# A change to a kernel

A Trainium2 kernel in Tile. Each change is traced through the code before it is run; then its result is given, and at the end why.

## The inputs

From the reference program:

~~~python
D_MODEL = 1024
BATCH = 1
SEQ = 512
DEPTH = 2
HEAD_DIM = 64
N_SB_HEADS = 12
SB_WIDTH = N_SB_HEADS * HEAD_DIM
N_MEM_HEADS = 4
MEM_WIDTH = N_MEM_HEADS * HEAD_DIM
MEM_TOKENS = 256
MIX_WIDTH = SB_WIDTH + MEM_WIDTH
POOL_WINDOWS = (2, 4, 8, 16)
N_POOL_GROUPS = len(POOL_WINDOWS)
POOL_WIDTH = SB_WIDTH
POOL_GROUP = POOL_WIDTH // N_POOL_GROUPS
D_FF = -(-8 * D_MODEL // (3 * 256)) * 256
SB_BLOCK = 128
N_A_LAYERS = DEPTH // 2
N_B_LAYERS = DEPTH - N_A_LAYERS
EPS = 1e-6
kernel_name = "yoco_pool_stickbreak_hybrid"
_drawn_inputs = setup_inputs
def setup_inputs(seed: int = 0) -> dict:
    key = jax.random.key(seed)
    ks = jax.random.split(key, 24)
    f32 = jnp.float32
    out_gain = (2.0 * DEPTH) ** -0.5
    def w(k, shape, fan_in, gain=1.0):
        return jax.random.normal(k, shape, f32) * (gain * fan_in ** -0.5)
    def g(k, shape):
        return 1.0 + 0.05 * jax.random.normal(k, shape, f32)
    na, nb = N_A_LAYERS, N_B_LAYERS
    return {
        "x": jax.random.normal(ks[0], (BATCH, SEQ, D_MODEL), f32),
        "mem": jax.random.normal(ks[1], (BATCH, MEM_TOKENS, D_MODEL), f32),
        "mem_norm": g(ks[2], (D_MODEL,)),
        "a_norm_mix": g(ks[3], (na, D_MODEL)),
        "a_w_in": w(ks[4], (na, D_MODEL, MIX_WIDTH), D_MODEL),
        "a_w_group": w(ks[5], (na, N_POOL_GROUPS, POOL_GROUP, POOL_GROUP), POOL_GROUP),
        "a_scale": g(ks[6], (na, POOL_WIDTH)),
        "a_w_mem_kv": w(ks[7], (na, D_MODEL, 2 * MEM_WIDTH), D_MODEL),
        "a_w_out": w(ks[8], (na, MIX_WIDTH, D_MODEL), MIX_WIDTH, out_gain),
        "a_norm_ffn": g(ks[9], (na, D_MODEL)),
        "a_w_gu": w(ks[10], (na, D_MODEL, 2 * D_FF), D_MODEL),
        "a_w_down": w(ks[11], (na, D_FF, D_MODEL), D_FF, out_gain),
        "kv_norm": g(ks[12], (D_MODEL,)),
        "w_kv": w(ks[13], (D_MODEL, 2 * SB_WIDTH), D_MODEL),
        "b_norm_mix": g(ks[14], (nb, D_MODEL)),
        "b_w_q": w(ks[15], (nb, D_MODEL, MIX_WIDTH), D_MODEL),
        "b_w_mem_kv": w(ks[16], (nb, D_MODEL, 2 * MEM_WIDTH), D_MODEL),
        "b_w_out": w(ks[17], (nb, MIX_WIDTH, D_MODEL), MIX_WIDTH, out_gain),
        "b_norm_ffn": g(ks[18], (nb, D_MODEL)),
        "b_w_gu": w(ks[19], (nb, D_MODEL, 2 * D_FF), D_MODEL),
        "b_w_down": w(ks[20], (nb, D_FF, D_MODEL), D_FF, out_gain),
        "final_norm": g(ks[21], (D_MODEL,)),
    }
def setup_inputs(seed=0):
    import zlib
    import numpy as np
    out = dict(_drawn_inputs(seed))
    spreads = {}
    factors = {'mem_norm': 8.0,
     'a_norm_mix': 3.14,
     'a_scale': 2.838,
     'a_norm_ffn': 2.81,
     'kv_norm': 4.167,
     'b_norm_mix': 8.0,
     'b_norm_ffn': 3.206}
    for name, (base, spread) in spreads.items():
        noise = np.random.default_rng([zlib.crc32(name.encode()), seed]).standard_normal(out[name].shape)
        drawn = base * np.exp(spread * noise) if base else spread * noise
        out[name] = __import__('jax').numpy.asarray(drawn.astype(out[name].dtype))
    for name, factor in factors.items():
        out[name] = (out[name] * factor).astype(out[name].dtype)
    return out
~~~

## The kernel

This version passes the check below. Parts that the changes do not touch are left out, as marked.

~~~python
from contextlib import ExitStack
import numpy as np
import concourse.bass as bass
import concourse.tile as tile
from concourse import mybir
from concourse.masks import make_identity
from concourse._compat import with_exitstack
F32 = mybir.dt.float32
F32R = mybir.dt.float32r
AF = mybir.ActivationFunctionType
ALU = mybir.AluOpType
AX = mybir.AxisListType
PSUM = bass.MemoryType.PSUM
P = 128
S = 512
D = 1024
KD = D // P
# ... lines 18 to 44 stand in the diff
QKV_GROUPS = [
    [("q", 6), ("q", 7)],
    [("k", 0), ("q", 0), ("k", 1), ("q", 1)],
    [("k", 2), ("q", 2), ("k", 3), ("q", 3)],
# ... lines 49 to 56 stand in the diff
        nc = self.nc
# ... lines 58 to 64 stand in the diff
        nc.scalar.dma_start(self.gains, a["gains"])
        self.ident = self.const.tile([P, P], F32, name="ident")
        make_identity(nc, self.ident)
        self.ones = self.const.tile([P, 1], F32, name="ones")
# ... lines 69 to 74 stand in the diff
        tag = TAG_OF[name]
        return self.tp.tile([P, cols], dtype, tag=tag, name=name, bufs=SLOTS[tag])
    def small(self, name, cols):
        return self.tp.tile([P, 4], F32, tag=name, name=name, bufs=4)[:, :cols]
    def ps(self, name, tag="at"):
        return self.pp.tile([P, S], F32, tag=tag, name=name, bufs=NACC if tag == "acc" else 8 - NACC)
    def any_ps(self, name):
        self.turn = (self.turn + 1) % 8
        return self.ps(name, "acc" if self.turn < NACC else "at")
    def gain(self, g, k):
# ... lines 85 to 103 stand in the diff
        else:
            for c0, c1, g in gains:
                nc.scalar.activation(wh[:, c0:c1], w[:, c0:c1], AF.Copy, scale=self.gain(g, k))
                nc.vector.scalar_tensor_tensor(
                    out=wl[:, c0:c1], in0=w[:, c0:c1], scalar=self.gain(g, k),
                    in1=wh.bitcast(F32)[:, c0:c1], op0=ALU.mult, op1=ALU.subtract)
        return wh, wl
    def split(self, src, name="sp"):
        cols = src.shape[-1]
        h = self.t(name + "h", F32R, cols)
        lo = self.t(name + "l", F32R, cols)
        self.nc.scalar.copy(h, src)
        self.nc.vector.tensor_tensor(out=lo, in0=src, in1=h.bitcast(F32), op=ALU.subtract)
        return h, lo
    def mm3(self, ps, wh, wl, xh, xl, first, last):
        mm = self.nc.tensor.matmul
        mm(ps, wh, xh, start=first, stop=False)
        mm(ps, wh, xl, start=False, stop=False)
        mm(ps, wl, xh, start=False, stop=last)
# ... lines 123 to 167 stand in the diff
            yield ps
    def xr(self, k):
        return self.xh[k], self.xl[k]
# ... lines 171 to 186 stand in the diff
                    u1 = self.t("u1")
# ... lines 188 to 244 stand in the diff
        nc.vector.scalar_tensor_tensor(
            out=v[:, :, 64:128], in0=src, scalar=rs, in1=v.bitcast(F32)[:, :, 0:64], op0=ALU.mult, op1=ALU.subtract)
        return v
    def transpose_block(self, blocks, q0):
        nc = self.nc
        tp = self.ps("tp")
        for i, blk in enumerate(blocks):
            nc.tensor.transpose(tp[:, i * P:(i + 1) * P], blk, self.ident)
        return self.split(tp[:, :len(blocks) * P], "at")
    def finish_head(self, av, o, r):
# ... lines 255 to 261 stand in the diff
        z = self.ps("zm")
        for i in range(2):
            t = 2 * pr + i
            nc.tensor.matmul(z[:, i * M:(i + 1) * M], qs[:, t * P:(t + 1) * P], kh, start=True, stop=False)
# ... lines 266 to 283 stand in the diff
        d0 = qb * P
        z = self.ps("zs")
        q = qs[:, d0:end]
# ... lines 287 to 294 stand in the diff
                                channel_multiplier=1, compare_op=ALU.is_gt, fill=0.0)
        it = self.t("it")
        nc.vector.tensor_tensor_scan(out=it[:, :end][:, ::-1], data0=nb[:, :end][:, ::-1],
                                     data1=nb[:, :end][:, ::-1], initial=1.0, op0=ALU.mult, op1=ALU.bypass)
        nc.vector.tensor_tensor(out=be[:, :end - 1], in0=be[:, :end - 1], in1=it[:, 1:end], op=ALU.mult)
        return be
    def heads(self, nh, nu, lag, ready, weights, nkb, blocks, v, vready, done):
        wts, avs, ats = {}, {}, {}
        q = []
        def weigh(h, i):
            while not ready(h):
                yield
            wts[h, i] = weights(h, i)
        def turn(h, kb):
            ats[h, kb] = self.transpose_block(blocks(wts, h, kb), kb)
        def apply(h, kb):
# ... lines 311 to 322 left out
        for s in range(total):
# ... lines 324 to 334 left out
            yield
def weave(main, *sides, n=1.0):
    last, due = None, 0.0
    for last in main:
        due += n
        while due >= 1.0:
            due -= 1.0
            for side in sides:
                if next(side, 0) != 0:
                    break
    return last
def drain(g):
    for _ in g:
        pass
@with_exitstack
def trunk_kernel(ctx: ExitStack, tc: tile.TileContext, a, out):
# ... lines 351 to 377 stand in the diff
            if h % 2 == 0:
                o[h // 2] = net.t("om")
            net.finish_head(av, o[h // 2], (h % 2) * 64)
            if h % 2:
# ... lines 382 to 441 stand in the diff
                    net.mm3(ps[o], wh[:, b], wl[:, b], ph[3 * sg + i], pl[3 * sg + i],
                            i == ins[o][0], i == ins[o][-1])
            yield
        for o in range(3):
            n = 3 * sg + o
            h, lo = net.t("mixh", F32R), net.t("mixl", F32R)
            nc.scalar.activation(h, ps[o], AF.Copy, scale=net.ascale(n))
            nc.vector.scalar_tensor_tensor(out=lo, in0=ps[o], scalar=net.ascale(n), in1=h.bitcast(F32),
# ... lines 450 to 464 stand in the diff
        h, lo = net.split(m2, "mem")
        for i in range(2):
            b = slice(i * M, (i + 1) * M)
# ... lines 468 to 497 stand in the diff
            n = 4 * ng + i
            x[n] = net.old_x(n, ps[i])
            net.new_x(n, x[n])
            net.stat_add(st, x[n], nc.gpsimd)
    st = net.ffn("a", G_AFFN, x, st)
    qst, kst = [None] * 16, [None] * 12
    qm = [None] * 4
    box = {}
    vt = {}
# ... lines 507 to 543 stand in the diff
        def done(h, av):
            if h % 2 == 0:
                o[h // 2] = net.t("ob")
            net.finish_head(av, o[h // 2], (h % 2) * 64)
            if h % 2:
# ... lines 549 to 572 stand in the diff
            n = 4 * ng + i
            x[n] = net.old_x(n, ps[i])
            net.new_x(n, x[n])
            net.stat_add(st, x[n], nc.gpsimd)
    net.ffn("b", G_BFFN, x, st, final=True)
def _feature_major(x):
    x = np.asarray(x)[0]
    return np.ascontiguousarray(x.T.reshape(-1, P, x.shape[0]).transpose(1, 0, 2))
def _chunks(bricks, cb=2):
    b = np.stack(bricks)
    n, p, c = b.shape
    return np.ascontiguousarray(b.reshape(n // cb, cb, p, c).transpose(0, 2, 1, 3))
def _rows(w, k):
    return w[k * P:(k + 1) * P]
def _by_k(w, cols, ks=None):
    ks = range(w.shape[0] // P) if ks is None else ks
    return [_rows(w, k)[:, cols] for k in ks]
def kernel(**inputs):
# ... lines 591 to 593 left out
    arr = {"x": _feature_major(w["x"]), "mem": _feature_major(w["mem"])}
    gains = [w["mem_norm"], w["a_norm_mix"][0], w["a_norm_ffn"][0], w["kv_norm"], w["b_norm_mix"][0],
             w["b_norm_ffn"][0], w["final_norm"], w["a_scale"][0]]
    arr["gains"] = np.ascontiguousarray(np.concatenate([g.reshape(-1, P).T for g in gains], axis=1))
    halves = [slice(0, 512), slice(512, 1024)]
    cols = [np.concatenate([np.arange(n * P, (n + 1) * P) for n in ns]) for ns in IN_GROUPS]
    arr["a_in"] = _chunks([b for c in cols for b in _by_k(w["a_w_in"][0], c)])
    arr["a_out"] = _chunks([b for c in halves for b in _by_k(w["a_w_out"][0], c, A_ORDER)])
    arr["b_out"] = _chunks([b for c in halves for b in _by_k(w["b_w_out"][0], c, B_ORDER)])
    for l in "ab":
        arr[f"{l}_mem"] = _chunks(_by_k(w[f"{l}_w_mem_kv"][0], slice(0, 512)))
        gu, dn = w[f"{l}_w_gu"][0], w[f"{l}_w_down"][0]
        bl = []
        for j in range(0, NJ, 2):
            cols = np.concatenate([np.arange(c, c + P) for c in (j * P, FF + j * P, (j + 1) * P, FF + (j + 1) * P)])
# ... lines 609 to 628 stand in the diff
    for k, v in arr.items():
# ... lines 630 to 636 stand in the diff
    return np.ascontiguousarray(y.transpose(1, 0, 2).reshape(D, S).T)[None]
~~~

## The check

Each version is built for the chip and then run in the instruction-level simulator with its race detector on. The run must end, and the outputs must be finite and agree with the reference within bounds. A version can fail by a data race, a semaphore race, a deadlock, NaN or inf, wrong values, a read of memory that it has not written, or a refusal by the build. The simulator fills memory that was never written with NaN and refuses most reads of bytes that still belong to an earlier tile. Tile gives a tile its slot at its first write; tiles of one tag take their slots in the order in which the code first writes them, while other ready work may be reordered; a deadlock over slots is found when the kernel is built.

## Change 1, to the kernel above

~~~diff
--- before.py
+++ after.py
@@ -18,27 +18,32 @@
 M = 256
 FF = 2816
 NJ = FF // P
-PARTS = [(0, 8), (8, 16), (16, 22)]
+PARTS = {
+    "a": [((0, 8), [(0, 8)]), ((8, 16), [(8, 16)]), ((16, 22), [(16, 22)])],
+    "b": [((0, 8), [(0, 8)]), ((8, 16), [(8, 16)]), ((16, 22), [(16, 18)])],
+}
+LAST = (18, 22)
 EPS = 1e-6
 SCALE = 0.125
 G_MEM, G_AMIX, G_AFFN, G_KV, G_BMIX, G_BFFN, G_FIN = range(7)
 WINDOWS = (2, 4, 8, 16)
-IN_GROUPS = [(3, 4, 5, 6), (0, 1, 2, 7)]
-A_ORDER = (3, 4, 5, 6, 0, 1, 2, 7)
+IN_GROUPS = [(6, 7, 4, 5), (0, 1, 2, 3)]
+A_ORDER = (0, 1, 2, 3, 4, 5, 6, 7)
 B_ORDER = (6, 7, 0, 1, 2, 3, 4, 5)
 NRAW = 4
-SLOTS = {"xs": 16, "hm": 22, "kq": 16, "wt": 8, "nb": 4, "at": 4, "ev": 4, "ss": 2, "rb": 3}
+SLOTS = {"xs": 16, "hm": 16, "kq": 8, "v": 8, "k2": 6, "hl": 2, "wt": 8, "nb": 3, "at": 4, "ev": 3, "ss": 1, "rb": 3}
 TAG_OF = {}
 for _tag, _names in {
     "xs": "xh xl",
-    "hm": "hh hl mixh mixl memh meml khl v4",
-    "kq": "xin x qs kh kl pph ppl",
-    "wt": "pt be u s pf sg",
+    "hm": "hh hl mixh mixl memh meml v4_a_mem",
+    "kq": "xin qs khl_a_mem",
+    "v": "vs khl_b_mem v4_b_mem",
+    "wt": "pt be u s pf sg xg",
     "nb": "nb it g1 u1 sq bc o",
-    "at": "ath atl",
+    "at": "ath atl sql",
     "ev": "tb kf om ob qf qkf memraw",
     "ss": "ssq",
-    "rb": "rb",
+    "rb": "rb ssm",
 }.items():
     for _n in _names.split():
         TAG_OF[_n] = _tag
@@ -49,8 +54,41 @@
     [("k", 4), ("q", 4), ("k", 5), ("q", 5)],
 ]
 NACC = 4
-RA = (1.0, 1.0, 1.0)
-B_PLAN = [(("g", 0), 0), (("g", 1), 1), (("v", 0), 1), (("g", 2), 1.4), (("g", 3), 1.4), (("v", 1), 1)]
+AHEAD = 2
+WARM = 20
+RA = (0.16, 0.92, 1.0, 1.0)
+RB = 1.0
+LAG_M = 4
+LAG_S = 5
+A_ATT = 1.41
+B_PLAN = [(('g', 0), 0), (('g', 1), 0.88), (('v', 0), 0.6), (('g', 2), 1.28), (('v', 1), 0.6), (('g', 3), 1.71), (('v', 2), 1.05)]
+def _plan():
+    k8 = list(range(KD))
+    def ffn(l, g):
+        out = []
+        for (j0, j1), downs in PARTS[l]:
+            for _ in range(j0, j1, 2):
+                out.append((f"{l}_gu", k8, [(0, 512, g)]))
+            for d0, d1 in downs:
+                out += [(f"{l}_down", list(range(d0, d1)), None)] * 2
+        if l == "b":
+            out.append(("b_last", list(range(*LAST)) * 2, None))
+        return out
+    def qk(gi):
+        return f"b_qk{gi}", k8, [(i * P, (i + 1) * P, G_KV if t == "k" else G_BMIX)
+                                 for i, (t, _) in enumerate(QKV_GROUPS[gi])]
+    plan = []
+    for l in "ab":
+        plan += [("a_in", k8, [(0, 512, G_AMIX)]), (f"{l}_mem", k8, [(0, 512, G_MEM)])]
+    plan += [("a_group", list(range(6)), None)]
+    plan += [("a_out", k8, None)] * 2
+    plan += ffn("a", G_AFFN)
+    for (t, i), _ in B_PLAN:
+        plan.append((f"b_v{i}", k8, [(0, 256, G_KV)]) if t == "v" else qk(i))
+    plan += [("b_out", k8, None)] * 2
+    plan += ffn("b", G_BFFN)
+    return plan
+PLAN = _plan()
 class Net:
     def __init__(self, ctx, tc, a, out):
         self.ctx, self.tc, self.nc, self.a, self.out = ctx, tc, tc.nc, a, out
@@ -58,7 +96,6 @@
         self.const = ctx.enter_context(tc.tile_pool(name="const", bufs=1))
         self.wp = ctx.enter_context(tc.tile_pool(name="wp", bufs=4))
         self.tp = ctx.enter_context(tc.tile_pool(name="tp", bufs=1))
-        self.vp = ctx.enter_context(tc.tile_pool(name="vp", bufs=4))
         self.pp = ctx.enter_context(tc.tile_pool(name="pp", bufs=1, space=PSUM))
         self.turn = 0
         self.gains = self.const.tile([P, 7 * KD + 6], F32, name="gains")
@@ -69,6 +106,10 @@
         nc.gpsimd.memset(self.ones, 1.0)
         self.mhalf = self.const.tile([P, 4], F32, name="mhalf")
         nc.gpsimd.memset(self.mhalf, -0.5)
+        warm = self.ps("warm")
+        for i in range(WARM):
+            nc.tensor.transpose(warm[:, (i % 4) * P:(i % 4 + 1) * P], self.ident, self.ident)
+        self.feed, self.ahead = self.bricks(), []
         self.xh = [None] * KD
         self.xl = [None] * KD
     def t(self, name, dtype=F32, cols=S):
@@ -85,19 +126,41 @@
         return self.gains[:, g * KD + k:g * KD + k + 1]
     def ascale(self, n):
         return self.gains[:, 7 * KD + n:7 * KD + n + 1]
-    def stream(self, name):
-        w = self.a[name]
-        nch, _, cb, cols = w.shape
-        for c in range(nch):
-            t = self.wp.tile([P, cb, cols], F32, tag="wraw", name=f"wr_{name}_{c}", bufs=NRAW)
-            self.nc.sync.dma_start(t, w[c])
-            for b in range(cb):
-                yield t[:, b, :]
-    def wsplit(self, w, k, gains=None):
+    def bricks(self):
+        at, chunk = {}, {}
+        for name, ks, gains in PLAN:
+            w = self.a[name]
+            _, _, cb, cols = w.shape
+            for k in ks:
+                i = at.get(name, 0)
+                at[name] = i + 1
+                c, b = divmod(i, cb)
+                if b == 0:
+                    t = self.wp.tile([P, cb, cols], F32, tag="wraw", name=f"wr_{name}_{c}", bufs=NRAW)
+                    if i == 0 and name == "a_in":
+                        for j in range(cb):
+                            self.nc.sync.dma_start(t[:, j, :], w[c, :, j, :])
+                    else:
+                        self.nc.sync.dma_start(t, w[c])
+                    chunk[name] = t
+                yield name, self.wsplit(chunk[name][:, b, :], k, gains, name == "b_last")
+    def next_brick(self, name):
+        while len(self.ahead) <= AHEAD:
+            nxt = next(self.feed, None)
+            if nxt is None:
+                break
+            self.ahead.append(nxt)
+        got, parts = self.ahead.pop(0)
+        assert got == name
+        return parts
+    def wsplit(self, w, k, gains=None, stays=False):
         nc = self.nc
         cols = w.shape[-1]
-        wh = self.wp.tile([P, cols], F32R, tag="wh", name="wh", bufs=4)
-        wl = self.wp.tile([P, cols], F32R, tag="wl", name="wl", bufs=4)
+        if stays:
+            wh, wl = self.t("xh", F32R), self.t("xl", F32R)
+        else:
+            wh = self.wp.tile([P, cols], F32R, tag="wh", name="wh", bufs=4)
+            wl = self.wp.tile([P, cols], F32R, tag="wl", name="wl", bufs=4)
         if gains is None:
             nc.scalar.copy(wh, w)
             nc.vector.tensor_tensor(out=wl, in0=w, in1=wh.bitcast(F32), op=ALU.subtract)
@@ -123,45 +186,62 @@
     def stat_add(self, st, src, eng):
         nc = self.nc
         first = "acc" not in st
-        sq = self.t("ssq" if first else "sq", F32, src.shape[-1])
+        sq = self.t(("ssq" if src.shape[-1] == S else "ssm") if first else "sq", F32, src.shape[-1])
         nc.scalar.activation(sq, src, AF.Square)
         if first:
             st["acc"] = sq
         else:
             eng.tensor_tensor(out=st["acc"], in0=st["acc"], in1=sq, op=ALU.add)
-    def stat_end(self, st):
-        nc = self.nc
-        acc = st["acc"]
-        width = acc.shape[-1]
+    def stat_rs(self, st, more=()):
+        nc = self.nc
+        sums = [st["acc"], *more]
+        width = sums[0].shape[-1]
         nt = width // P
         ps = self.ps("ps_ss")
-        for t in range(nt):
-            nc.tensor.matmul(ps[:, t:t + 1], acc[:, t * P:(t + 1) * P], self.ones, start=True, stop=True)
+        for i, acc in enumerate(sums):
+            for t in range(nt):
+                nc.tensor.matmul(ps[:, t:t + 1], acc[:, t * P:(t + 1) * P], self.ones, start=i == 0 and t == 0,
+                                 stop=i == len(sums) - 1 and t == nt - 1)
         var = self.small("var", nt)
         nc.vector.tensor_scalar(out=var, in0=ps[:, :nt], scalar1=1.0 / D, scalar2=EPS, op0=ALU.mult, op1=ALU.add)
         rs = self.small("rs", nt)
         nc.gpsimd.tensor_tensor(out=rs, in0=var, in1=self.mhalf[:, :nt], op=ALU.pow)
         bc = self.t("bc", F32, width)
         nc.vector.tensor_copy(bc.rearrange("p (t f) -> p t f", t=nt), rs.unsqueeze(2).broadcast_to([P, nt, P]))
+        st["bc"] = bc
+        return rs
+    def stat_rb(self, st, in_psum=False):
+        nc = self.nc
+        bc = st["bc"]
+        width = bc.shape[-1]
         pb = self.ps("ps_bc")
-        for t in range(nt):
+        for t in range(width // P):
             nc.tensor.transpose(pb[:, t * P:(t + 1) * P], bc[:, t * P:(t + 1) * P], self.ident)
+        if in_psum:
+            return pb[:, :width]
         rb = self.t("rb", F32, width)
         nc.scalar.copy(rb, pb[:, :width])
-        return rs, rb
+        return rb
+    def scales(self, rs):
+        sp, sn = self.small("sp", 4), self.small("sn", 4)
+        self.nc.vector.tensor_scalar(out=sp, in0=rs, scalar1=SCALE, scalar2=None, op0=ALU.mult)
+        self.nc.vector.tensor_scalar(out=sn, in0=rs, scalar1=-SCALE, scalar2=None, op0=ALU.mult)
+        return sp, sn
     def new_x(self, n, src):
         self.xh[n], self.xl[n] = self.split(src, "x")
     def old_x(self, n, src):
         nc = self.nc
-        x = self.t("x")
+        if n % 2 == 0:
+            self.xpair = self.tp.tile([P, 2, S], F32, tag="k2", name="x", bufs=SLOTS["k2"])
+        x = self.xpair[:, n % 2, :]
         nc.vector.tensor_tensor(out=x, in0=src, in1=self.xh[n].bitcast(F32), op=ALU.add)
         nc.vector.tensor_tensor(out=x, in0=x, in1=self.xl[n].bitcast(F32), op=ALU.add)
         return x
-    def gemm(self, bricks, ks, rhs, nb, gains=None, alone=False):
+    def gemm(self, name, ks, rhs, nb, alone=False):
         ps = [self.any_ps("acc") if alone else self.ps("acc", "acc") for _ in range(nb)]
         for i, k in enumerate(ks):
-            wh, wl = self.wsplit(next(bricks), k, gains)
             xh, xl = rhs(k)
+            wh, wl = self.next_brick(name)
             for n in range(nb):
                 b = slice(n * P, (n + 1) * P)
                 self.mm3(ps[n], wh[:, b], wl[:, b], xh, xl, i == 0, i == len(ks) - 1)
@@ -171,16 +251,15 @@
     def ffn(self, name, gidx, x, st, final=False):
         nc = self.nc
         rb = None
-        gu = self.stream(f"{name}_gu")
-        dn = self.stream(f"{name}_down")
         nst = {}
-        for pi, (j0, j1) in enumerate(PARTS):
-            end = pi == len(PARTS) - 1
-            hs = []
+        hs = {}
+        for pi, ((j0, j1), downs) in enumerate(PARTS[name]):
             for j in range(j0, j1, 2):
-                for ps in self.gemm(gu, range(KD), self.xr, 4, [(0, 512, gidx)], True):
-                    if rb is None:
-                        rb = self.stat_end(st)[1]
+                for k, ps in enumerate(self.gemm(f"{name}_gu", range(KD), self.xr, 4, True)):
+                    if rb is None and k == 3:
+                        self.stat_rs(st)
+                    if rb is None and k == 6:
+                        rb = self.stat_rb(st)
                 for i in range(2):
                     g1 = self.t("g1")
                     nc.vector.tensor_tensor(out=g1, in0=ps[2 * i], in1=rb, op=ALU.mult)
@@ -188,57 +267,95 @@
                     nc.vector.tensor_tensor(out=u1, in0=ps[2 * i + 1], in1=rb, op=ALU.mult)
                     sg = self.t("sg")
                     nc.scalar.activation(sg, g1, AF.Sigmoid)
-                    nc.gpsimd.tensor_tensor(out=u1, in0=g1, in1=u1, op=ALU.mult)
+                    nc.vector.tensor_tensor(out=u1, in0=g1, in1=u1, op=ALU.mult)
                     nc.vector.tensor_tensor(out=u1, in0=u1, in1=sg, op=ALU.mult)
-                    hs.append(self.split(u1, "h"))
-            for ng in range(2):
-                for ps in self.gemm(dn, range(j1 - j0), lambda k: hs[k], 4, None, True):
-                    pass
-                for i in range(4):
-                    n = 4 * ng + i
-                    nc.vector.tensor_tensor(out=x[n], in0=ps[i], in1=x[n], op=ALU.add)
-                    if end:
-                        if not final:
+                    hs[j + i] = self.split(u1, "h")
+            for d0, d1 in downs:
+                end = d1 == NJ
+                for ng in range(2):
+                    for ps in self.gemm(f"{name}_down", range(d0, d1), lambda k: hs[k], 4, True):
+                        pass
+                    for i in range(4):
+                        n = 4 * ng + i
+                        nc.vector.tensor_tensor(out=x[n], in0=ps[i], in1=x[n], op=ALU.add)
+                        if end:
                             self.new_x(n, x[n])
-                        self.stat_add(nst, x[n], nc.vector if final else nc.gpsimd)
+                            self.stat_add(nst, x[n], nc.vector)
         if final:
-            rb = self.stat_end(nst)[1]
+            self.finish(hs, x)
+        return nst
+    def finish(self, hs, x):
+        nc = self.nc
+        ks = range(*LAST)
+        w = [[self.next_brick("b_last") for _ in ks] for _ in range(2)]
+        def scaled(tok, st):
+            xg = []
             for n in range(KD):
-                o = self.t("o")
-                nc.vector.scalar_tensor_tensor(
-                    out=o, in0=x[n], scalar=self.gain(G_FIN, n), in1=rb, op0=ALU.mult, op1=ALU.mult)
-                nc.sync.dma_start(self.out[:, n, :], o)
-        return nst
-    def stack_q(self, qf):
-        nc = self.nc
+                if n % 2 == 0:
+                    xg.append(self.t("xg").rearrange("p (i t) -> p i t", i=2))
+                nc.scalar.activation(xg[-1][:, n % 2, :], x[n][:, tok], AF.Copy, scale=self.gain(G_FIN, n))
+            rb = self.stat_rb(st, True)
+            for n in range(KD):
+                o = xg[n // 2]
+                nc.vector.tensor_tensor(out=o[:, n % 2, :], in0=o[:, n % 2, :], in1=rb, op=ALU.mult)
+                if n % 2:
+                    nc.sync.dma_start(self.out[:, n - 1:n + 1, tok], o)
+                    yield
+        done = iter(())
+        for th in range(2):
+            tok = slice(th * M, (th + 1) * M)
+            st, tail = {}, []
+            for n in range(KD):
+                ps = self.any_ps("last")[:, :M]
+                b = slice((n % 4) * P, (n % 4 + 1) * P)
+                for i, k in enumerate(ks):
+                    wh, wl = w[n // 4][i]
+                    self.mm3(ps, wh[:, b], wl[:, b], hs[k][0][:, tok], hs[k][1][:, tok], i == 0, i == len(ks) - 1)
+                xn = x[n][:, tok]
+                nc.vector.tensor_tensor(out=xn, in0=ps, in1=xn, op=ALU.add)
+                if n < KD - 3:
+                    self.stat_add(st, xn, nc.vector)
+                else:
+                    sq = self.t("sql", F32, M)
+                    nc.scalar.activation(sq, xn, AF.Square)
+                    tail.append(sq)
+                if n > 1:
+                    next(done, None)
+            self.stat_rs(st, tail)
+            drain(done)
+            done = scaled(tok, st)
+        drain(done)
+    def two(self, src, tag="hl"):
+        n = src.shape[-1]
+        hl = self.tp.tile([P, 2, n], F32R, tag=tag, name="hl", bufs=SLOTS[tag])
+        self.nc.scalar.copy(hl[:, 0, :], src)
+        self.nc.vector.tensor_tensor(out=hl[:, 1, :], in0=src, in1=hl.bitcast(F32)[:, 0, :], op=ALU.subtract)
+        return hl
+    def stack_q(self, src):
+        hl = self.two(src)
         out = []
         for par in range(2):
-            r, o = par * 64, 64 - par * 64
             t = self.t("qs", F32R)
-            nc.scalar.copy(t[r:r + 64], qf[r:r + 64])
-            nc.vector.tensor_tensor(out=t[o:o + 64], in0=qf[r:r + 64], in1=t.bitcast(F32)[r:r + 64], op=ALU.subtract)
+            for i in range(2):
+                self.nc.sync.dma_start(t.bitcast(F32)[64 * i:64 * i + 64], hl.bitcast(F32)[64 * par:64 * par + 64, i, :])
             out.append(t)
         return out
-    def dup_k(self, kf):
-        nc = self.nc
+    def dup_k(self, kf, name=None):
+        hl = self.two(kf)
         n = kf.shape[-1]
         out = []
         for par in range(2):
-            r, o = par * 64, 64 - par * 64
             if n == S:
-                h, lo = self.t("kh", F32R), self.t("kl", F32R)
+                t = self.tp.tile([P, 2, S], F32R, tag="k2", name="k2", bufs=SLOTS["k2"])
             else:
-                hl = self.t("khl", F32R)
-                h, lo = hl[:, :n], hl[:, n:]
-            nc.scalar.copy(h[r:r + 64], kf[r:r + 64])
-            nc.scalar.copy(h[o:o + 64], kf[r:r + 64])
-            nc.vector.tensor_tensor(out=lo[r:r + 64], in0=kf[r:r + 64], in1=h.bitcast(F32)[r:r + 64], op=ALU.subtract)
-            nc.scalar.copy(lo[o:o + 64], lo.bitcast(F32)[r:r + 64])
-            out.append((h, lo))
+                t = self.t(name, F32R).rearrange("p (i n) -> p i n", i=2)
+            for i in range(2):
+                self.nc.sync.dma_start(t.bitcast(F32)[64 * i:64 * i + 64], hl.bitcast(F32)[64 * par:64 * par + 64])
+            out.append((t[:, 0, :], t[:, 1, :]))
         return out
-    def stack_v(self, ps, nh, rs):
-        nc = self.nc
-        v = self.t("v4", F32R) if nh == 4 else self.vp.tile([P, nh * P], F32R, tag="v", name="v")
+    def stack_v(self, ps, nh, rs, name):
+        nc = self.nc
+        v = self.t(name, F32R)
         v = v.rearrange("p (h d) -> p h d", h=nh)
         src = ps.rearrange("p (h d) -> p h d", h=nh)
         nc.scalar.activation(v[:, :, 0:64], src, AF.Copy, scale=rs)
@@ -255,7 +372,7 @@
         tb = self.t("tb")
         self.nc.scalar.copy(tb[0:64], av[64:128])
         self.nc.vector.tensor_tensor(out=o[r:r + 64], in0=av[0:64], in1=tb[0:64], op=ALU.add)
-    def mem_weights(self, qs, kd, pr):
+    def mem_weights(self, qs, kd, pr, sp, sn):
         nc = self.nc
         kh, kl = kd
         pt = self.t("pt")
@@ -266,18 +383,18 @@
             nc.tensor.matmul(z[:, i * M:(i + 1) * M], qs[:, t * P:(t + 1) * P], kl, start=False, stop=True)
         mx = self.small("mx", 2)
         nc.vector.tensor_reduce(out=mx, in_=z.rearrange("p (a m) -> p a m", a=2), axis=AX.X, op=ALU.max)
-        nc.vector.tensor_scalar(out=mx, in0=mx, scalar1=-SCALE, scalar2=None, op0=ALU.mult)
+        nc.vector.tensor_tensor(out=mx, in0=mx, in1=sn[:, 2 * pr:2 * pr + 2], op=ALU.mult)
         sm = self.small("sm", 2)
         for i in range(2):
             b = slice(i * M, (i + 1) * M)
-            nc.scalar.activation(pt[:, b], z[:, b], AF.Exp, scale=SCALE, bias=mx[:, i:i + 1],
+            nc.scalar.activation(pt[:, b], z[:, b], AF.Exp, scale=sp[:, 2 * pr + i:2 * pr + i + 1], bias=mx[:, i:i + 1],
                                  accum_out=sm[:, i:i + 1])
         nc.vector.reciprocal(sm, sm)
         for i in range(2):
             b = slice(i * M, (i + 1) * M)
-            nc.vector.tensor_scalar(out=pt[:, b], in0=pt[:, b], scalar1=sm[:, i:i + 1], scalar2=None, op0=ALU.mult)
+            nc.scalar.activation(pt[:, b], pt[:, b], AF.Copy, scale=sm[:, i:i + 1])
         return pt
-    def sb_weights(self, qs, kd, qb):
+    def sb_weights(self, qs, kd, qb, sp, sn):
         nc = self.nc
         kh, kl = kd
         end = (qb + 1) * P
@@ -287,8 +404,8 @@
         nc.tensor.matmul(z[:, :end], q, kh[:, :end], start=True, stop=False)
         nc.tensor.matmul(z[:, :end], q, kl[:, :end], start=False, stop=True)
         be, nb = self.t("be"), self.t("nb")
-        nc.scalar.activation(nb[:, :end], z[:, :end], AF.Sigmoid, scale=-SCALE)
-        nc.scalar.activation(be[:, :end], z[:, :end], AF.Sigmoid, scale=SCALE)
+        nc.scalar.activation(nb[:, :end], z[:, :end], AF.Sigmoid, scale=sn[:, qb:qb + 1])
+        nc.scalar.activation(be[:, :end], z[:, :end], AF.Sigmoid, scale=sp[:, qb:qb + 1])
         nc.gpsimd.affine_select(out=nb[:, d0:end], in_=nb[:, d0:end], pattern=[[-1, P]], base=0,
                                 channel_multiplier=1, compare_op=ALU.is_gt, fill=1.0)
         nc.gpsimd.affine_select(out=be[:, d0:end], in_=be[:, d0:end], pattern=[[-1, P]], base=0,
@@ -351,27 +468,26 @@
     nc = tc.nc
     net = Net(ctx, tc, a, out)
     def mem_kv(name, mh, ml, rs, rb, res):
-        bricks = net.stream(name)
-        pk = [net.ps("acck", "acc") for _ in range(2)]
-        pv = [net.ps("accv", "acc") for _ in range(2)]
+        pk = net.ps("acck", "acc").rearrange("p (n m) -> p n m", n=2)
+        pv = net.ps("accv", "acc").rearrange("p (n m) -> p n m", n=2)
         for k in range(KD):
-            wh, wl = net.wsplit(next(bricks), k, [(0, 512, G_MEM)])
+            wh, wl = net.next_brick(name)
             for n in range(2):
                 b = slice(n * P, (n + 1) * P)
-                net.mm3(pk[n][:, :M], wh[:, b], wl[:, b], mh[k], ml[k], k == 0, k == KD - 1)
+                net.mm3(pk[:, n, :], wh[:, b], wl[:, b], mh[k], ml[k], k == 0 and n == 0, k == KD - 1 and n == 1)
             for m in range(2):
                 b = slice(m * P, (m + 1) * P)
-                net.mm3(pv[m][:, :M], mh[k][:, b], ml[k][:, b], wh[:, M:], wl[:, M:], k == 0, k == KD - 1)
+                net.mm3(pv[:, m, :], mh[k][:, b], ml[k][:, b], wh[:, M:], wl[:, M:], k == 0 and m == 0, k == KD - 1 and m == 1)
             yield
         kd = []
         for n in range(2):
             kf = net.t("kf", F32, M)
-            nc.vector.tensor_tensor(out=kf, in0=pk[n][:, :M], in1=rb(), op=ALU.mult)
-            kd += net.dup_k(kf)
-        v = [net.stack_v(pv[m][:, :M], 4, rs()[:, m:m + 1]) for m in range(2)]
+            nc.vector.tensor_tensor(out=kf, in0=pk[:, n, :], in1=rb(), op=ALU.mult)
+            kd += net.dup_k(kf, "khl_" + name)
+        v = [net.stack_v(pv[:, m, :], 4, rs()[:, m:m + 1], "v4_" + name) for m in range(2)]
         res.append((kd, v))
         yield
-    def mem_attn(qs, kv, mh, ml):
+    def mem_attn(qs, kv, mh, ml, scales):
         kd, v = kv
         o = {}
         def done(h, av):
@@ -382,60 +498,52 @@
                 mh[6 + h // 2], ml[6 + h // 2] = net.split(o[h // 2], "mix")
         def blocks(w, h, kb):
             return [w[h, t // 2][:, (t % 2) * M + kb * P:(t % 2) * M + (kb + 1) * P] for t in range(4)]
-        return net.heads(4, 2, 3, lambda h: qs[h] is not None, lambda h, i: net.mem_weights(qs[h], kd[h], i),
+        return net.heads(4, 2, LAG_M, lambda h: qs[h] is not None, lambda h, i: net.mem_weights(qs[h], kd[h], i, *scales()),
                          2, blocks, lambda h, kb: v[kb][:, h, :], lambda h: True, done)
     mh, ml = [None] * KD, [None] * KD
     mix = lambda k: (mh[k], ml[k])
     st = {}
     def load_x(k):
-        x = net.t("xin")
-        nc.sync.dma_start(x, a["x"][:, k, :])
+        x = xin.pop(k)
         net.new_x(k, x)
-        net.stat_add(st, x, nc.gpsimd)
-        return net.xr(k)
+        return net.xr(k), x
     inv = net.const.tile([P, 16], F32, name="inv")
     nc.gpsimd.iota(inv, pattern=[[1, 16]], base=1, channel_multiplier=0, allow_small_or_imprecise_dtypes=True)
     nc.vector.reciprocal(inv, inv)
-    win = net.stream("a_in")
     rb = None
     ph, pl = [None] * 6, [None] * 6
     qs = [None] * 4
-    def pool_tile(n, ps):
+    def evac_u(ps):
         u = net.t("u")
         nc.vector.tensor_tensor(out=u, in0=ps, in1=rb, op=ALU.mult)
+        return u
+    def pool_tile(n, u):
+        pf = net.t("pf")
+        sm = net.t("s")
         rows = {}
         for half in range(2):
             rows.setdefault((n * P + half * 64) // 192, []).append(half)
-        cur, sh = u, 1
-        pf = net.t("pf")
-        for gi, w in enumerate(WINDOWS):
-            need = [h for g, hs in rows.items() if g >= gi for h in hs]
-            if not need:
-                break
-            r0, r1 = min(need) * 64, (max(need) + 1) * 64
-            nx = net.t("s")
-            eng = nc.gpsimd if gi % 2 else nc.vector
-            eng.tensor_tensor(out=nx[r0:r1, sh:], in0=cur[r0:r1, sh:], in1=cur[r0:r1, :S - sh], op=ALU.add)
-            nc.vector.tensor_copy(nx[r0:r1, :sh], cur[r0:r1, :sh])
-            if gi in rows:
-                q0, q1 = min(rows[gi]) * 64, (max(rows[gi]) + 1) * 64
-                e = w - 1
-                nc.vector.scalar_tensor_tensor(out=pf[q0:q1, e:], in0=nx[q0:q1, e:], scalar=1.0 / w, in1=u[q0:q1, e:],
-                                               op0=ALU.mult, op1=ALU.subtract)
-                nc.vector.tensor_tensor(out=pf[q0:q1, :e], in0=nx[q0:q1, :e], in1=inv[q0:q1, :e], op=ALU.mult)
-                nc.vector.tensor_tensor(out=pf[q0:q1, :e], in0=pf[q0:q1, :e], in1=u[q0:q1, :e], op=ALU.subtract)
-            cur, sh = nx, w
-        ph[n], pl[n] = net.split(pf, "pp")
+        for g, halves in rows.items():
+            w = WINDOWS[g]
+            r = slice(min(halves) * 64, (max(halves) + 1) * 64)
+            nc.vector.tensor_tensor_scan(out=sm[r, :w], data0=u[r, :w], data1=u[r, :w], initial=0.0,
+                                         op0=ALU.add, op1=ALU.bypass)
+            nc.vector.tensor_tensor_scan(out=sm[r, w:], data0=u[r, w:], data1=u[r, :S - w], initial=sm[r, w - 1:w],
+                                         op0=ALU.add, op1=ALU.subtract)
+            e = w - 1
+            nc.vector.scalar_tensor_tensor(out=pf[r, e:], in0=sm[r, e:], scalar=1.0 / w, in1=u[r, e:],
+                                           op0=ALU.mult, op1=ALU.subtract)
+            nc.vector.tensor_tensor(out=pf[r, :e], in0=sm[r, :e], in1=inv[r, :e], op=ALU.mult)
+            nc.vector.tensor_tensor(out=pf[r, :e], in0=pf[r, :e], in1=u[r, :e], op=ALU.subtract)
+        hl = net.two(pf, "k2")
+        ph[n], pl[n] = hl[:, 0, :], hl[:, 1, :]
     def mem_q(n, ps):
-        qf = net.t("qf")
-        nc.vector.tensor_tensor(out=qf, in0=ps, in1=rb, op=ALU.mult)
-        qs[2 * n], qs[2 * n + 1] = net.stack_q(qf)
-    wg = net.stream("a_group")
+        qs[2 * n], qs[2 * n + 1] = net.stack_q(ps)
     def group(sg):
         ps = [net.ps("accg", "acc") for _ in range(3)]
         ins = {0: (0, 1), 1: (0, 1, 2), 2: (1, 2)}
         for i in range(3):
-            wh, wl = net.wsplit(next(wg), 0)
+            wh, wl = net.next_brick("a_group")
             for o in range(3):
                 if i in ins[o]:
                     b = slice(o * P, (o + 1) * P)
@@ -450,15 +558,21 @@
                                            op0=ALU.mult, op1=ALU.subtract)
             mh[n], ml[n] = h, lo
         yield
-    for ps in net.gemm(win, range(KD), load_x, 4, [(0, 512, G_AMIX)]):
-        pass
-    rb = net.stat_end(st)[1]
-    mem_q(0, ps[3])
-    for i in range(3):
-        pool_tile(3 + i, ps[i])
+    xs, xin = {}, {}
+    def fetch_x(k):
+        xin[k] = net.t("xin")
+        nc.sync.dma_start(xin[k], a["x"][:, k, :])
+    fetch_x(0)
+    def x_at(k):
+        if k < 4:
+            for i in range(4) if k == 3 else (0,):
+                fetch_x(k + 1 + i)
+        for i in range(k, KD if k == 4 else k + 1):
+            if i not in xs:
+                xs[i], xin[i] = load_x(i)
+        return xs[k]
     memh, meml = [], []
     mst, kvs = {}, []
-    mq = {}
     def load_mem(k):
         m2 = net.t("memraw")
         nc.sync.dma_start(m2.rearrange("p (k m) -> p k m", k=2), a["mem"][:, k:k + 2, :])
@@ -468,30 +582,55 @@
             memh.append(h[:, b])
             meml.append(lo[:, b])
             net.stat_add(mst, m2[:, b], nc.gpsimd)
-    for k, ps in enumerate(net.gemm(win, range(KD), net.xr, 4, [(0, 512, G_AMIX)])):
+    def pool_tiles(ns, us):
+        for n, u in zip(ns, us):
+            pool_tile(n, u)
+            yield
+    for k, ps in enumerate(net.gemm("a_in", range(KD), x_at, 4, True)):
+        for i in (k,) if k < 4 else range(4, KD) if k == 4 else ():
+            net.stat_add(st, xin.pop(i), nc.gpsimd)
+        if k % 2 and k > 1:
+            load_mem(k - 3)
+        if k == 5:
+            rs = net.stat_rs(st)
+            sc = net.scales(rs)
+        if k == 7:
+            rb = net.stat_rb(st)
+    us = [evac_u(ps[i]) for i in (2, 3)]
+    for i in range(2):
+        mem_q(i, ps[i])
+    load_mem(6)
+    pt = pool_tiles((4, 5), us)
+    for k, _ in enumerate(mem_kv("a_mem", memh, meml, lambda: mrs, lambda: mrb, kvs)):
+        if k == 2:
+            mrs = net.stat_rs(mst)
+        if k == 5:
+            mrb = net.stat_rb(mst)
         if k % 2:
-            load_mem(k - 1)
-    mem_q(1, ps[3])
-    for i in range(3):
-        pool_tile(i, ps[i])
-    for _ in mem_kv("a_mem", memh, meml, lambda: mq["rs"], lambda: mq["rb"], kvs):
-        if not mq:
-            mq["rs"], mq["rb"] = net.stat_end(mst)
-    ma = mem_attn(qs, kvs[0], mh, ml)
-    weave(mem_kv("b_mem", memh, meml, lambda: mq["rs"], lambda: mq["rb"], kvs), ma, n=RA[0])
-    weave(group(1), ma, n=RA[1])
+            next(pt, None)
+    drain(pt)
+    ma = mem_attn(qs, kvs[0], mh, ml, lambda: sc)
+    ps = weave(net.gemm("a_in", range(KD), net.xr, 4, True), ma, n=RA[0])
+    us = [evac_u(ps[i]) for i in range(4)]
+    pt = pool_tiles(range(4), us)
+    weave(mem_kv("b_mem", memh, meml, lambda: mrs, lambda: mrb, kvs), pt, ma, n=RA[1])
+    drain(pt)
     weave(group(0), ma, n=RA[2])
+    weave(group(1), ma, n=RA[3])
     st = {}
-    wo = net.stream("a_out")
     x = [None] * KD
     for ng in range(2):
-        g = net.gemm(wo, A_ORDER, mix, 4)
+        g = net.gemm("a_out", A_ORDER, mix, 4)
         if ng == 0:
+            due = 0.0
             for k in A_ORDER:
                 while mh[k] is None:
                     next(ma)
                 ps = next(g)
-                next(ma, None)
+                due += A_ATT
+                while due >= 1.0:
+                    due -= 1.0
+                    next(ma, None)
         for ps in g:
             pass
         for i in range(4):
@@ -507,37 +646,33 @@
     mh, ml = [None] * KD, [None] * KD
     def qkv(gi):
         tiles = QKV_GROUPS[gi]
-        gains = []
-        for i, (t, _) in enumerate(tiles):
-            g = G_KV if t == "k" else G_BMIX
-            if gains and gains[-1][2] == g:
-                gains[-1] = (gains[-1][0], (i + 1) * P, g)
-            else:
-                gains.append((i * P, (i + 1) * P, g))
-        for ps in net.gemm(net.stream(f"b_qk{gi}"), range(KD), net.xr, len(tiles), gains):
-            if "rb" not in box:
-                box["rs"], box["rb"] = net.stat_end(st)
+        for k, ps in enumerate(net.gemm(f"b_qk{gi}", range(KD), net.xr, len(tiles), gi == 0)):
+            if gi == 0 and k == 4:
+                box["rs"] = net.stat_rs(st)
+                box["sc"] = net.scales(box["rs"])
+            if gi == 0 and k == 7:
+                box["rb"] = net.stat_rb(st)
             yield
         for i, (t, n) in enumerate(tiles):
-            f = net.t("qkf")
-            nc.vector.tensor_tensor(out=f, in0=ps[i], in1=box["rb"], op=ALU.mult)
             if t == "k":
+                f = net.t("qkf")
+                nc.vector.tensor_tensor(out=f, in0=ps[i], in1=box["rb"], op=ALU.mult)
                 kst[2 * n], kst[2 * n + 1] = net.dup_k(f)
             elif n < 6:
-                qst[2 * n], qst[2 * n + 1] = net.stack_q(f)
+                qst[2 * n], qst[2 * n + 1] = net.stack_q(ps[i])
             else:
-                qm[2 * n - 12], qm[2 * n - 11] = net.stack_q(f)
+                qm[2 * n - 12], qm[2 * n - 11] = net.stack_q(ps[i])
             yield
-    def vproj(half):
-        ps = [net.ps("accv", "acc") for _ in range(4)]
-        bricks = net.stream(f"b_v{half}")
+    def vproj(part):
+        ps = [net.ps("accv", "acc") for _ in range(2)]
+        ps = [ps[t // 2][:, (t % 2) * M:(t % 2 + 1) * M] for t in range(4)]
         for k in range(KD):
-            wh, wl = net.wsplit(next(bricks), k, [(0, 384, G_KV)])
+            wh, wl = net.next_brick(f"b_v{part}")
             for t in range(4):
                 b = slice(t * P, (t + 1) * P)
-                net.mm3(ps[t][:, :384], net.xh[k][:, b], net.xl[k][:, b], wh, wl, k == 0, k == KD - 1)
+                net.mm3(ps[t], net.xh[k][:, b], net.xl[k][:, b], wh, wl, k == 0 and t % 2 == 0, k == KD - 1 and t % 2 == 1)
             yield
-        vt[half] = [net.stack_v(ps[t][:, :384], 6, box["rs"][:, t:t + 1]) for t in range(4)]
+        vt[part] = [net.stack_v(ps[t], 4, box["rs"][:, t:t + 1], "vs") for t in range(4)]
         yield
     def attention():
         o = {}
@@ -549,24 +684,29 @@
                 mh[h // 2], ml[h // 2] = net.split(o[h // 2], "mix")
         def blocks(w, h, kb):
             return [w[h, qb][:, kb * P:(kb + 1) * P] for qb in range(kb, 4)]
-        return net.heads(12, 4, 5, lambda h: qst[h] is not None and kst[h] is not None,
-                         lambda h, i: net.sb_weights(qst[h], kst[h], i), 4, blocks,
-                         lambda h, kb: vt[h // 6][kb][:, h % 6, :], lambda h: h // 6 in vt, done)
+        return net.heads(12, 4, LAG_S, lambda h: qst[h] is not None and kst[h] is not None,
+                         lambda h, i: net.sb_weights(qst[h], kst[h], i, *box["sc"]), 4, blocks,
+                         lambda h, kb: vt[h // 4][kb][:, h % 4, :], lambda h: h // 4 in vt, done)
     att = attention()
-    ma = mem_attn(qm, kvs[1], mh, ml)
+    ma = mem_attn(qm, kvs[1], mh, ml, lambda: box["sc"])
     for step, n in B_PLAN:
         g = vproj(step[1]) if step[0] == "v" else qkv(step[1])
         weave(g, ma, att, n=n)
     st = {}
-    wo = net.stream("b_out")
     x = [None] * KD
     for ng in range(2):
-        g = net.gemm(wo, B_ORDER, mix, 4)
+        g = net.gemm("b_out", B_ORDER, mix, 4)
         if ng == 0:
+            due = 0.0
             for k in B_ORDER:
                 while mh[k] is None:
                     next(att)
                 ps = next(g)
+                due += RB
+                while due >= 1.0:
+                    due -= 1.0
+                    next(att, None)
+            drain(att)
         for ps in g:
             pass
         for i in range(4):
@@ -609,20 +749,23 @@
             bl += _by_k(gu, cols)
         arr[f"{l}_gu"] = _chunks(bl)
         bl = []
-        for j0, j1 in PARTS:
-            for c in halves:
-                bl += _by_k(dn, c, range(j0, j1))
+        for _, downs in PARTS[l]:
+            for d0, d1 in downs:
+                for c in halves:
+                    bl += _by_k(dn, c, range(d0, d1))
         arr[f"{l}_down"] = _chunks(bl)
+        if l == "b":
+            arr["b_last"] = _chunks([b for c in halves for b in _by_k(dn, c, range(*LAST))])
     grp = np.zeros((2, 3 * P, 3 * P), w["a_w_group"].dtype)
     for g in range(4):
         b = slice((g % 2) * 192, (g % 2 + 1) * 192)
         grp[g // 2, b, b] = w["a_w_group"][0, g]
-    arr["a_group"] = _chunks([grp[g, i * P:(i + 1) * P] for g in (1, 0) for i in range(3)], 3)
+    arr["a_group"] = _chunks([grp[g, i * P:(i + 1) * P] for g in (0, 1) for i in range(3)], 3)
     for gi, tiles in enumerate(QKV_GROUPS):
         mats = [(w["w_kv"] if t == "k" else w["b_w_q"][0])[:, n * P:(n + 1) * P] for t, n in tiles]
         arr[f"b_qk{gi}"] = _chunks(_by_k(np.concatenate(mats, axis=1), slice(None)))
-    for half in range(2):
-        arr[f"b_v{half}"] = _chunks(_by_k(w["w_kv"], slice(768 + 384 * half, 768 + 384 * (half + 1))))
+    for i in range(3):
+        arr[f"b_v{i}"] = _chunks(_by_k(w["w_kv"], slice(768 + M * i, 768 + M * (i + 1))), 4)
     nc = bacc.Bacc("TRN2", target_bir_lowering=False, num_devices=1)
     aps = {}
     feed = {}
@@ -630,7 +773,7 @@
         feed[f"in_{k}_dram"] = v
         aps[k] = nc.dram_tensor(f"in_{k}_dram", v.shape, mybir.dt.from_np(v.dtype), kind="ExternalInput").ap()
     out = nc.dram_tensor("out_0_dram", (P, KD, S), F32, kind="ExternalOutput").ap()
-    with tile.TileContext(nc) as tc:
+    with tile.TileContext(nc, schedule_with_timeline_sim=True) as tc:
         trunk_kernel(tc, aps, out)
     r = run_bass_kernel_spmd(nc, [feed], core_ids=[0])
     y = r.results[0]["out_0_dram"]
~~~

### Trace

**Step 1. Hunks in order.**
- Constants: `PARTS` per layer, `LAST`, new column and row orders, new `SLOTS` and `TAG_OF` (tags v, k2, hl).
- `_plan`/`PLAN`: one global weight order. `Net`: pool vp dropped, 20 warm-up transposes into a PSUM tile "warm".
- `bricks`/`next_brick`/`wsplit(stays)`: prefetch of two bricks; last bricks kept in tag xs.
- `stat_rs`/`stat_rb`/`scales`; paired `x` in k2; `gemm` by name.
- `ffn`, `finish`: split last down projection, token halves.
- `two`, `stack_q`, `dup_k` by DMA; `stack_v` by name.
- Per-row `sp`, `sn` in the weights; `mem_kv` and `vproj` share PSUM banks.
- `pool_tile` by scans; new driver order; host packing; a scheduler flag.

**Step 2. SBUF bytes.** In 2 KiB units: xs 16, hm 16, kq 8, v 8, k2 6×2, hl 2×2, wt 8, nb 3, at 4, ev 3, ss 1, rb 3 = 86, or 176128 B. The largest wraw chunk is a_group, 3×384×4 = 4608 B, ×4 = 18432. wh and wl: 16384. Small tags var, rs, sp, sn, mx, sm: 6×4×32 = 768. Const: 256+512+32+32+64 = 896. Sum 212608 B. The Trainium skill's SBUF page gives about 208 KiB. It fits by about 200 B, which is tight.

**Step 3. Does the plan order match the consumers?** Driver: a_in, a_mem, a_in, b_mem, group 0, group 1, a_out twice, ffn a, B_PLAN, b_out twice, ffn b. `PLAN` has the same sequence; `a_group` is packed `for g in (0, 1)`. `assert got == name` holds. b_down has 2·(8+8+2) = 36 bricks, b_last 8, b_v 8 in chunks of 4: all divide. wh: two ahead plus the current one is 3 of 4 slots. Brick 0 of b_last is split while the last b_down bricks run; xs tiles were last read by the last gu gemm, earlier in the code. 8×2 = 16 slots, exact.

**Step 4. First a_in loop.** k=0: `fetch_x(1)`, load 0. k=3: fetches 4..7. k=4: loads 4..7. `xin` is popped, restored by `xs[i], xin[i] = load_x(i)`, then popped by `stat_add`. At k=5 all eight squares are in. Eight xin in kq 8. Columns (6,7,4,5): ps[0], ps[1] go to `mem_q`, ps[2], ps[3] to pool tiles 4 and 5. Correct.

**Step 5. Can statistics starve for PSUM?** `stat_rs` takes an "at" bank while the gemm holds banks whose evacuation needs rb. `any_ps` turns: first a_in 1,2,3,4 gives one "at". The second a_in brings the turn to 0. ffn a starts 1..4, one "at"; its 17 gemms end at turn 4. qkv 0 takes 5,6, two "at". ffn b takes 7,0,1,2, one "at". A bank is free each time, so no cycle. `finish` starts at 3; each "last" bank is freed by an add that does not need `pb`.

**Step 6. Shared banks.** `pk[:, n, :]` with start only at `k == 0 and n == 0`. By the PSUM page the first flag clears the bits of the whole bank, so n=1 meets clear bits and overwrites, then accumulates. All 128 partitions are written. `vproj` starts at `t % 2 == 0`, and `stat_rs` only at the first column; both follow the same rule, with disjoint columns. Same-bank TensorE order is queue order. Correct.

**Step 7. hm slots.** Mem 8 + v4_a 2 = 10 while b_mem runs. After it the 8 go free. Group outputs 12 + mix6 2 + v4_a 2 = 16; mix7 is written after the last `v4_a` read. It fits exactly. ffn: 8×2 = 16; for b the last part needs 12, kept into `finish`.

**Step 8. k2, kq and v in phase B.** Side steps per plan item: 10, 5, 15, 5, 20, 9. The total of `heads` is left out; taking up to 16 for memory attention, at k3 of group 2 about 27−16 = 11 attention steps have been emitted, and heads 0 and 1 need 8. For k5 about 36 against 24. kq: q2, q3 reuse the memory queries, which are finished. v: khl_b 4 + v4_b 2 + vs 2 = 8; the next ones reuse khl_b, then v4_b, then vs of heads 0..3. Each release stands earlier in the code. Phase A's k2 holds six pool pairs, freed by the groups before x.

**Step 9. Smaller tags.** nb 3: bc plus sq, or nb plus it. ev 3: om, kf or qkf, tb. wt: four u, pf, s, one pt = 7 of 8. rb 3: ssm, rb, mrb. ss 1: each ssq is read by `stat_rs` before the next is written.

**Step 10. Stacking.** `t` rows 0-63 get h, rows 64-127 get lo of head par; `dup_k` puts h in both halves of slice 0 and lo in both of slice 1. The product is (h+lo)·(kh+kl), as needed. Memory k: 512 columns viewed as 2×256. Both DMA sides are viewed as F32, so nothing casts on the sync queue. Is F32R data arriving by DMA accepted by the matmul? The bytes were rounded by `two`; the Trainium skill does not say whether a builder check looks further.

**Step 11. Scales.** Queries are no longer multiplied by rb. `sp[:, qb]` is SCALE·rs for token qb·128+p, the partition of z. Memory uses column 2·pr+i, and bias is max·sn with rs positive. Equal mathematics.

**Step 12. Pool scan.** Window 4: the first scan gives sums for t=0..3; the second starts at `sm[r, 3:4]` and adds u[t], subtracts u[t−4]. Rows are the same for all operands, so start quadrants agree. Rounding drift over 512 steps is small.

**Step 13. finish.** For th=0, n=0..4 go to ssm, n=5..7 to sql (3 of 4 at slots). `scaled` yields four times, at n=2..5 of th=1. The final multiply has one PSUM input. Output slice [P, 2, 256] matches. The statistics cover all eight tiles. ffn b never has `d1 == NJ`, so x stays intact until `finish`.

**Step 14. Warm-up.** "warm" is written from `ident` after `make_identity`, never read, and freed.

**Step 15. Weighing.** No traced place fails. The riskiest new accesses are the DMA-built F32R operands, closed for values by `hl.bitcast(F32)[64 * par:64 * par + 64, i, :]`, and the margin of about 200 B. Left over are a build refusal or an unseen slot cycle in `heads`. The forecast is a pass.

Verdict before the run: it passes the check (chance of passing: 81 in 100).

### Result

The version passed the check.

## Why change 1 passed

A near version deadlocked:

~~~text
DeadlockException: Deadlock detected!
Tile ssq_10048 (needed by I-10049, InstActivation from kernel.py::186) is waiting for a slot of tag 'ss' of pool 'tp' (bufs=1); all of that tag's slots are held by ssq_9930.
If the tiles on a line above must be live at the same time, raise bufs= for their tag or give some of them another tag.
  line 749, in kernel: with tile.TileContext(nc, schedule_with_timeline_sim=True) as tc:
~~~

From that version to this one (the hunks that bear on the fault; 9 others are left out):

~~~diff
--- before.py
+++ after.py
@@ -39,10 +39,10 @@
     "kq": "xin qs khl_a_mem",
     "v": "vs khl_b_mem v4_b_mem",
-    "wt": "pt be u s pf sg",
+    "wt": "pt be u s pf sg xg",
     "nb": "nb it g1 u1 sq bc o",
-    "at": "ath atl",
+    "at": "ath atl sql",
     "ev": "tb kf om ob qf qkf memraw",
     "ss": "ssq",
-    "rb": "rb",
+    "rb": "rb ssm",
 }.items():
     for _n in _names.split():
@@ -183,5 +187,5 @@
         nc = self.nc
         first = "acc" not in st
-        sq = self.t("ssq" if first else "sq", F32, src.shape[-1])
+        sq = self.t(("ssq" if src.shape[-1] == S else "ssm") if first else "sq", F32, src.shape[-1])
         nc.scalar.activation(sq, src, AF.Square)
         if first:
@@ -294,19 +312,18 @@
                     wh, wl = w[n // 4][i]
                     self.mm3(ps, wh[:, b], wl[:, b], hs[k][0][:, tok], hs[k][1][:, tok], i == 0, i == len(ks) - 1)
-                nc.vector.tensor_tensor(out=x[n][:, tok], in0=ps, in1=x[n][:, tok], op=ALU.add)
-                if n < KD - 1:
-                    self.stat_add(st, x[n][:, tok], nc.vector)
+                xn = x[n][:, tok]
+                nc.vector.tensor_tensor(out=xn, in0=ps, in1=xn, op=ALU.add)
+                if n < KD - 3:
+                    self.stat_add(st, xn, nc.vector)
                 else:
-                    self.stat_add(tail_st := {}, x[n][:, tok], nc.vector)
-                    tail.append(tail_st["acc"])
+                    sq = self.t("sql", F32, M)
+                    nc.scalar.activation(sq, xn, AF.Square)
+                    tail.append(sq)
+                if n > 1:
+                    next(done, None)
             self.stat_rs(st, tail)
-            rb = self.stat_rb(st, True)
-            for n in range(0, KD, 2):
-                o = self.tp.tile([P, 2, M], F32, tag="nb", name="o", bufs=SLOTS["nb"])
-                for i in range(2):
-                    nc.vector.scalar_tensor_tensor(
-                        out=o[:, i, :], in0=x[n + i][:, tok], scalar=self.gain(G_FIN, n + i), in1=rb,
-                        op0=ALU.mult, op1=ALU.mult)
-                nc.sync.dma_start(self.out[:, n:n + 2, tok], o)
+            drain(done)
+            done = scaled(tok, st)
+        drain(done)
     def two(self, src, tag="hl"):
         n = src.shape[-1]
~~~

The easiest place to break is `finish`. `self.stat_rs(st, tail)` reads the running sum and every tail square, so each of them must hold its slot until the matmuls that read it.

In the near version both came from `stat_add`. Its `self.t("ssq" if first else "sq", ...)` took tag `ss` for the sum at n=0. It took `ss` again at n=7, because `tail_st := {}` is empty. `ss` has one slot. The second square waits for the first to be released, and the release waits for `stat_rs`, which needs the second.

The ids fit this place. From the n=0 tile, one square, six rounds of 17 ids (two tiles, 12 matmuls, add, square, add) and 14 more give 9930+1+102+14+1 = 10048, the waiting tile. The message's `InstActivation` I-10049 is its square.

This version names the 256-wide sum `ssm` (tag `rb`, 3 slots) and puts the three tail squares n=5..7 in `sql` (tag `at`, 4 slots). The test `src.shape[-1] == S` leaves `ss` to the full-width sums, each read before the next begins. The deciding rule comes from the message: tiles that must be live together need as many slots. The near fault was found at build time, so nothing reached a chip.

The trace in hindsight. The forecast was right. Step 13 decided it with "n=5..7 to sql (3 of 4 at slots)", and step 9 covered `ss`. Neither said that `stat_rs(st, tail)` reads all four tiles, each held until its matmuls, and step 15 ranked other risks first.

One phrase in step 13 is false: "x stays intact until `finish`". Each `x[n]` takes three in-place adds in ffn b, after the down ranges ending at 8, 16 and 18; only `new_x` and `stat_add` are skipped.

Recounted and holding: 212608 B with about 200 B spare, 36 b_down bricks, the PSUM turns, and side steps 10, 5, 15, 5, 20, 9. Step 8 rested on the left-out body of `heads` and a guessed 16 steps. The pass settles the doubts on F32R data by DMA, on space and on a cycle in `heads`, for the build and simulator only.

To carry over. When a sum is split into a running tile and tail tiles that one later step reads together, count the slots of each tile's tag up to that step, including tags picked inside a helper by a "first" test.
